# Multi-head graph attention layer over an edge list with sorted keys

A Trainium2 kernel in Tile, and a series of changes to it. Each change is traced through the code, then its result is given.

The kernel packs each edge into one numeric key, sorts the keys with min/max steps on the vector engine, and passes them through the DRAM buffers `skey1` and `skey2` so that each of 32 destination blocks gets 16 windows of 128 edges, one per group of 256 source nodes. For every block, `onehot` turns the window's fields into one-hot matrices, and `gather` multiplies them on the tensor engine with `xa` (source scores and features) and `adb` (identity and destination scores). The scalar engine takes exponentials, the vector engine forms weighted values, and `sums` accumulates numerators and denominators per destination in PSUM. `Finish` transposes these sums, projects them through `Wbd`, scales them by the inverse denominator and stores rows of `out`; the blocks are software-pipelined, so these stages run one or two blocks behind. Semaphores and slot reuse are generated from the recorded reads and writes of each tile, and an `If` branch accumulates over further windows when a group overflows.

## The inputs

The reference program's inputs, by name, type and shape:

~~~text
x: float32 [4096, 64]
edge_index: int32 [2, 50000]
weight: float32 [4, 64, 64]
att_src: float32 [4, 64]
att_dst: float32 [4, 64]
~~~

## The kernel

This version passes the check below. Parts that the changes do not touch are left out, as marked.

~~~python
import dataclasses
from contextlib import ExitStack
import numpy as np
import concourse.bass as bass
import concourse.tile as tile
from concourse import mybir
from concourse._compat import with_exitstack
from concourse.masks import make_identity
P = 128
ALPHA = 0.2
F32 = mybir.dt.float32
BF16 = mybir.dt.bfloat16
I32 = mybir.dt.int32
OP = mybir.AluOpType
ACTF = mybir.ActivationFunctionType
AX = mybir.AxisListType.X
PSUM = bass.MemoryType.PSUM
L = 512
RUN = 8
NR = P // RUN
RL = RUN * L
RUN1 = 4
SETS = RUN // RUN1 * 2
W1 = L // SETS
W2 = 128
BD = 128
FINE = 2
SOON = 13
WARM = 26
EARLY = 12
REST = 2
LATER = 34
KPAD = float(1 << 24)
LOW = 80
HIGH = 24
BLOCK = 1 << 15
HALF = 1 << 14
FIELD = ~0x7F80
def av(a, off, *dims):
    return dataclasses.replace(a, offset=a.offset + off, ap=[list(a.ap[0])] + [list(d) for d in dims])
@with_exitstack
def kernel_body(ctx: ExitStack, tc: tile.TileContext, x: bass.AP, edge_index: bass.AP,
                         weight: bass.AP, att_src: bass.AP, att_dst: bass.AP, out: bass.AP):
    nc = tc.nc
    V, S, G, T = nc.vector, nc.scalar, nc.gpsimd, nc.tensor
    N, Din = x.shape
    H, _, Dout = weight.shape
    E = edge_index.shape[1]
    NB = N // P
    ND = -(-N // BD)
    NI = -(-ND // 8)
    SG = N // NR
    C = H * Dout
    CW = C + H
    XC = Din + H
    assert (N, Din, H, Dout) == (4096, 64, 4, 64)
    E0, rem = divmod(E, P)
    EL = E0 + (rem > 0)
    assert EL <= L
    t64 = edge_index.tensor
    ei = dataclasses.replace(t64, shape=[t64.shape[0], t64.shape[1], 2], dtype=I32).ap()
    skey1 = nc.dram_tensor("gat_sorted1", (1, P * L + W1), F32).ap()
    skey2 = nc.dram_tensor("gat_sorted2", (1, P * L + W2), I32).ap()
    bin_dram = nc.dram_tensor("gat_bins", (8 * NI, NR, 2, W2), BF16).ap()
    cst = ctx.enter_context(tc.tile_pool(name="cst", bufs=1))
    order = ExitStack()
    order.enter_context(tc.manual_schedule())
    eS = cst.tile([P, EL, 2], I32)
    eD = cst.tile([P, EL, 2], I32)
    EH = EL // 2
    for e in (slice(0, EH), slice(EH, E0)):
        for t, k, eng in ((eS, 0, nc.sync), (eD, 1, nc.scalar)):
            eng.dma_start(out=t[:, e, :], in_=ei[k, 0:P * E0, :].rearrange("(p e) c -> p e c", p=P)[:, e, :])
    if rem:
# ... lines 75 to 79 left out
    pidx = cst.tile([P, 1], I32)
    G.iota(pidx[:], pattern=[[1, 1]], base=0, channel_multiplier=1)
    io = cst.tile([P, P], I32)
    G.iota(io[:], pattern=[[1, P]], base=0, channel_multiplier=0)
    ident = cst.tile([P, P], F32)
    make_identity(nc, ident[:])
    def bits(name, shift, mask):
        i = cst.tile([P, 1], I32, name=f"{name}_i")
        f = cst.tile([P, 1], F32, name=f"{name}_f")
        V.tensor_scalar(out=i[:], in0=pidx[:], scalar1=shift, scalar2=mask, op0=OP.logical_shift_right,
                        op1=OP.bitwise_and)
        G.tensor_copy(out=f[:], in_=i[:])
        return f
# ... lines 93 to 97 left out
    sig4 = cst.tile([P, 1], F32)
    G.tensor_tensor(out=sig4[:], in0=sj[0][:], in1=sj[1][:], op=OP.mult)
    sig8 = cst.tile([P, 1], F32)
    G.tensor_tensor(out=sig8[:], in0=sig4[:], in1=sj[2][:], op=OP.mult)
    ioF = cst.tile([P, P], F32)
    V.tensor_copy(out=ioF[:], in_=io[:])
    nb1 = cst.tile([P, NR + 1], F32)
# ... lines 105 to 112 left out
    mid = cst.tile([P, 2], F32)
    V.memset(mid[:, 0:1], 0.5 - N // 2)
    V.memset(mid[:, 1:2], upper)
    eps = cst.tile([P, 1], F32)
    G.memset(eps[:], 1e-8)
    ones = cst.tile([P, 1], F32)
    G.memset(ones[:], 1.0)
    goff = cst.tile([P, 1], F32)
    G.tensor_scalar(out=goff[:], in0=p8[:], scalar1=-float(SG * N), scalar2=None, op0=OP.mult)
    nb2 = cst.tile([P, ND + 1], F32)
# ... lines 123 to 125 left out
    pF = cst.tile([P, 2], F32)
    G.tensor_copy(out=pF[:, 0:1], in_=pidx[:])
    G.tensor_scalar(out=pF[:, 1:2], in0=pF[:, 0:1], scalar1=float(P), scalar2=None, op0=OP.add)
    off1 = cst.tile([P, SETS], F32)
# ... lines 130 to 132 left out
    off2 = cst.tile([P, 1], F32)
    G.tensor_scalar(out=off2[:], in0=pm16[:], scalar1=float(RL), scalar2=None, op0=OP.mult)
    boff = cst.tile([P, NI], F32)
    pg = cst.tile([P, 1], F32)
# ... lines 137 to 141 left out
    m16 = cst.tile([P, 16], F32)
    G.tensor_scalar(out=m16[:], in0=ioF[:, 0:16], scalar1=p8[:, 0:1], scalar2=None, op0=OP.is_equal)
    m8 = cst.tile([P, 8], F32)
    G.tensor_scalar(out=m8[:], in0=ioF[:, 0:8], scalar1=p16[:, 0:1], scalar2=None, op0=OP.is_equal)
    sel1 = cst.tile([P, SETS, P], F32)
# ... lines 147 to 149 left out
    sel2 = cst.tile([P, P], F32)
    G.tensor_scalar(out=sel2[:], in0=av(ioF[:], 0, [0, 8], [1, 16]), scalar1=p8[:, 0:1], scalar2=None,
                    op0=OP.is_equal)
    pad = cst.tile([1, W1], F32)
    G.memset(pad[:], KPAD)
    nc.gpsimd.dma_start(out=skey1[0:1, P * L:P * L + W1], in_=pad[:])
    padi = cst.tile([1, W2], I32)
    G.tensor_copy(out=padi[:], in_=pad[:, 0:W2])
    nc.gpsimd.dma_start(out=skey2[0:1, P * L:P * L + W2], in_=padi[:])
    identb = cst.tile([P, P], BF16)
    xa = cst.tile([P, NB, XC], BF16)
    AB = P + H
    adb = cst.tile([P, ND, AB], BF16)
    Wbd = cst.tile([P, 2, P], F32)
    wi1 = cst.tile([P, SETS], I32)
    ws1 = cst.tile([P, SETS], F32)
    we1 = cst.tile([P, SETS], F32)
    ws2 = cst.tile([P, NI], F32)
    we2 = cst.tile([P, NI], F32)
    over = cst.tile([1, 1], I32)
    long = cst.tile([P, 1], F32)
    most = cst.tile([1, 2], I32)
    class Sorter:
        def __init__(self, pool):
            self.a = [None, *(pool.tile([P, L], F32, name=n) for n in ("sA", "sB", "sZ", "sY"))]
        def begin(self, first):
            self.a[0] = first
            self.cur = 0
        def step(self, ring=4):
            s = self.a[self.cur]
            self.cur = self.cur % ring + 1
            return s, self.a[self.cur]
        def half(self, j, to=None):
            s, d = self.step()
            d = to or d
            h = 1 << j
            for o, op in ((0, OP.min), (h, OP.max)):
                V.tensor_tensor(out=av(d[:], o, [2 * h, L // (2 * h)], [1, h]),
                                in0=av(s[:], 0, [2 * h, L // (2 * h)], [1, h]),
                                in1=av(s[:], h, [2 * h, L // (2 * h)], [1, h]), op=op)
        def apart(self, j, width=L, cut=L // 2, right=False, at=0, mirror=False, opposed=False, ring=4, to=None):
            s, d = self.step(ring)
            d = to or d
            h = 1 << j
            n = width // (2 * h)
            whole = (0, [2 * h, n], [1, h])
            m = cut // (2 * h)
            if n > 1:
                parts = [(0, [2 * h, m], [1, h]), (2 * h * m, [2 * h, n - m], [1, h])]
            else:
                parts = [(0, [1, h // 2]), (h // 2, [1, h // 2])]
            if right and n > 1:
                parts.reverse()
            for (o, *dims), op in ((parts[0], OP.min), (whole, OP.max), (parts[1], OP.min)):
                low = at + o
                top = op == OP.max
                if mirror:
                    turned = [*dims[:-1], [-1, dims[-1][1]]]
                    i0 = o % (2 * h)
                    out = av(d[:], low + h * top, *dims)
                    in0 = av(s[:], low + h * top, *dims)
                    in1 = av(s[:], low - i0 + 2 * h - 1 - i0 - h * top, *turned)
                else:
                    out, in0, in1 = av(d[:], low + h * top, *dims), av(s[:], low, *dims), av(s[:], low + h, *dims)
                if opposed:
                    V.scalar_tensor_tensor(out=out, in0=in1, scalar=-1.0, in1=in0, op0=OP.mult, op1=op)
                else:
                    V.tensor_tensor(out=out, in0=in0, in1=in1, op=op)
        def pairs(self, alone):
            k = 8
            was = self.cur
            for at in (0, L // 2):
                self.cur = was
                self.apart(k - 1, L // 2, at=at, mirror=True)
                for j in range(k - 2, k - 1 - alone, -1):
                    self.apart(j, L // 2, L // 4, True, at)
            for j in range(k - 1 - alone, -1, -1):
                self.apart(j)
        def rows(self, first, n=L):
            w8 = -(-n // 8) * 8
            w128 = n // 128 * 128 if n % 128 <= 8 else L
            for k in range(first, 10):
                w = w8 if k <= 3 else w128 if k <= 7 else L
                if k <= 7:
                    for j in range(k - 1, -1, -1):
                        self.apart(j, w, 256 if k == 7 else 192, mirror=j == k - 1, ring=3)
                        if k == 4 and j == 2 and w < w8:
                            V.tensor_copy(out=self.a[1][:, w:w8], in_=self.a[3][:, w:w8])
                else:
                    self.apart(k - 1, w, mirror=True)
                    for j in range(k - 2, -1, -1):
                        self.apart(j, w if j > 6 else w128 if j > 2 else w8, right=k == 9)
                if k == 7:
                    assert self.cur == 1
        def turn(self, parts):
            s, d = self.step()
            w = L // parts
            for i in reversed(range(parts)):
                V.transpose(out=d[:, i * w:(i + 1) * w], in_=s[:, i * w:(i + 1) * w])
        def runs(self, size, then, to=None, fine=0, between=()):
            sig, levels = (sig4, 2) if size == 4 else (sig8, 3)
            s, z = self.step()
            y = self.step()[1]
            halves = (slice(L // 2, L), slice(0, L // 2))
            for c in halves:
                S.activation(out=y[:, c], in_=s[:, c], func=ACTF.Identity, scale=sig[:, 0:1])
            then()
            for c in reversed(halves):
                V.stream_shuffle(out=z[:, c], in_=s[:, c], mask=[p ^ 1 for p in range(32)])
            d = self.step()[1]
            for c in halves:
                V.scalar_tensor_tensor(out=d[:, c], in0=av(z[:], L - 1 - c.start, [-1, L // 2]), scalar=sig[:, 0:1],
                                       in1=y[:, c], op0=OP.mult, op1=OP.min)
            s, d = self.step()
            V.tensor_scalar(out=d[:], in0=s[:], scalar1=sj[0][:, 0:1], scalar2=None, op0=OP.mult)
            for m in range(1, levels):
                for j in range(8, -1, -1):
                    self.apart(j, right=True)
                self.turn(2)
                self.apart(m, right=True, opposed=True)
                for j in range(m - 1, -1, -1):
                    self.apart(j, right=True)
                self.turn(1)
            todo = list(between)
            for j in range(8, fine - 1, -1):
                if todo:
                    self.half(j, to=to if j == fine else None)
                    todo.pop(0)(self.a[self.cur])
                else:
                    self.apart(j, right=True, to=to if j == fine else None)
            assert not todo
            return to or self.a[self.cur]
    def store(skey, t):
        nc.sync.dma_start(out=skey[0, 0:P * L].rearrange("(p e) -> p e", p=P), in_=t[:])
    def below(pool, v, n, nbnd, nt, room):
        sgn = pool.tile([P, room + 1], F32, name="sgn")
        G.memset(sgn[:, 0:1], float(n))
        junk = pool.tile([P, n], F32, name="junk")
        todo = [lambda b=b: S.activation(out=junk[:], in_=v, func=ACTF.Sign, bias=nbnd[:, b:b + 1], scale=1.0,
                                         accum_out=sgn[:, b:b + 1]) for b in range(1, nt + 1)]
        if room > nt:
            todo.append(lambda: S.copy(out=sgn[:, nt + 1:room + 1], in_=av(sgn[:], nt, [0, room - nt])))
        return sgn, todo
    def counts(pp, sgn, nt, sels):
        ps = pp.tile([P, len(sels), nt + 1], F32, name="cnt_ps")
        for i, sel in enumerate(sels):
            T.matmul(out=ps[:, i, :], lhsT=sel, rhs=sgn[:], start=(i == 0), stop=True, skip_group_check=True)
        return ps
    def bounds(pool, ps):
        cnt = pool.tile([P, SETS, NR + 1], F32, name="cnt")
        pick = [pool.tile([P, SETS, NR], F32, name=f"pick{o}") for o in range(2)]
        sum = [pool.tile([P, SETS], F32, name=f"sum{o}") for o in range(2)]
        sides = (ws1, we1)
        steps = [lambda: V.tensor_scalar(out=cnt[:], in0=ps[:], scalar1=-0.5, scalar2=RUN1 * EL / 2, op0=OP.mult,
                                         op1=OP.add)]
        for f in (lambda o: V.tensor_tensor(out=pick[o][:], in0=cnt[:, :, o:o + NR],
                                            in1=av(m16[:], 0, [0, SETS], [1, NR]), op=OP.mult),
                  lambda o: V.tensor_reduce(out=sum[o][:], in_=pick[o][:], axis=AX, op=OP.add),
                  lambda o: V.tensor_tensor(out=sides[o][:], in0=sum[o][:], in1=off1[:], op=OP.add)):
            steps += [lambda f=f, o=o: f(o) for o in range(2)]
        steps.insert(-1, lambda: V.tensor_copy(out=wi1[:], in_=ws1[:]))
        for f in steps:
            f()
    class Stretches:
        def __init__(self, pool):
            self.cnt = pool.tile([P, 8 * NI + 1], F32, name="cnt")
            self.pick = [pool.tile([P, NI, 8], F32, name=f"pick{o}") for o in range(2)]
            self.sum = [pool.tile([P, NI], F32, name=f"sum{o}") for o in range(2)]
            self.at = [pool.tile([P, NI], I32, name=f"at{o}") for o in range(2)]
            self.to = [pool.tile([P, NI], I32, name=f"to{o}") for o in range(2)]
        def count(self):
            V.tensor_scalar(out=self.cnt[:], in0=self.ps[:, 0, :], scalar1=-0.5, scalar2=RUN * L / 2, op0=OP.mult,
                            op1=OP.add)
        def steps(self, o):
            up = o * ((1 << FINE) - 1)
            return (lambda: V.tensor_tensor(out=self.pick[o][:], in0=av(self.cnt[:], o, [8, NI], [1, 8]),
                                            in1=av(m8[:], 0, [0, NI], [1, 8]), op=OP.mult),
                    lambda: V.tensor_reduce(out=self.sum[o][:], in_=self.pick[o][:], axis=AX, op=OP.add),
                    lambda: V.tensor_scalar(out=self.at[o][:], in0=self.sum[o][:], scalar1=off2[:, 0:1],
                                            scalar2=float(up), op0=OP.add, op1=OP.add),
                    lambda: V.tensor_scalar(out=self.to[o][:], in0=self.at[o][:], scalar1=FINE, scalar2=FINE,
                                            op0=OP.logical_shift_right, op1=OP.logical_shift_left))
        def rest(self):
            return list(self.steps(1)) + [lambda t=t, i=i: V.tensor_copy(out=t[:], in_=i[:])
                                          for t, i in ((ws2, self.to[0]), (we2, self.to[1]))]
    def longest(pool, pp, k):
        ws, we = ((ws1, we1), (ws2, we2))[k]
        ps = pp.tile([1, P], F32, name=f"mx_ps{k}")
        mx = pool.tile([P, ws.shape[1]], F32, name=f"mx{k}")
        V.tensor_tensor(out=mx[:], in0=we[:], in1=ws[:], op=OP.subtract)
        mx1 = pool.tile([P, 1], F32, name=f"mxr{k}")
        V.tensor_reduce(out=mx1[:], in_=mx[:], axis=AX, op=OP.max)
        T.transpose(out=ps[:], in_=mx1[:], identity=ident[:])
        V.tensor_reduce(out=most[:, k:k + 1], in_=ps[:], axis=AX, op=OP.max)
    def excess(pool, win):
        side = 1 << FINE
        d = pool.tile([P, SETS + NI + 2 * NI * side], F32, name="over_d")
        mx = pool.tile([P, 1], F32, name="over_m")
# ... lines 348 to 357 left out
    def room(k, n):
        return nc.values_load(most[0:1, k:k + 1], min_val=0, max_val=RUN * n,
                              skip_runtime_bounds_check_because="a count of a run's edges")
    def fetch(pool, skey, start, n, to, what):
# ... lines 362 to 364 left out
        else:
            wi = pool.tile([P, w], I32, name=f"wi{what}")[:]
# ... lines 367 to 370 left out
    def group(pool, pp, start, between=(), busy=None, scores=None):
        fetch(pool, skey1, start, W1, raw, 1)
        kr = pool.tile([P, L], F32, name="kr")
# ... lines 374 to 381 left out
        st = Stretches(pool)
        def then():
            if between:
                for to, n in ((xa[:, :, 0:H], 0), (adb[:, :, P:AB], NB)):
                    S.copy(out=to, in_=scores[:, n:n + NB, :])
            for f in todo[SOON:]:
                f()
            if between:
                busy(EARLY, (sel2[:], sgn[:, WARM:WARM + 1]))
            st.ps = counts(pp, sgn, 8 * NI, [sel2[:]])
            if between:
                S.copy(out=adb[:, :, 0:P], in_=av(identb[:], 0, [0, ND], [1, P]))
                busy(LATER)
        ki = pool.tile([P, L], I32, name="ki")
        quiet = lambda keys: None
        store(skey2, so.runs(RUN, then, ki, FINE, [lambda keys: st.count(), *(between or (quiet, quiet)),
                                        *(lambda keys, f=f: f() for f in st.steps(0))]))
        return st
    def tables(pr, pps, scores):
        S.copy(out=identb[:], in_=ident[:])
        xf = pr.tile([P, NB, Din], F32)
        nc.scalar.dma_start(out=xf[:], in_=x.rearrange("(b p) d -> p b d", p=P))
        wS = pr.tile([Din, H, Dout], F32)
        nc.scalar.dma_start(out=wS[:], in_=weight.rearrange("h c o -> c h o"))
        attbd = pr.tile([P, 2, 4], F32)
        G.memset(attbd[:], 0.0)
        for h in range(H):
            for k, a in enumerate((att_src, att_dst)):
                nc.gpsimd.dma_start(out=attbd[(h % 2) * 64:(h % 2) * 64 + 64, h // 2, 2 * k + h % 2:2 * k + h % 2 + 1],
                                    in_=a[h:h + 1, :].rearrange("a o -> o a"))
        G.memset(Wbd[:], 0.0)
        for h in range(H):
            hh = h % 2
            nc.gpsimd.dma_start(out=Wbd[hh * 64:hh * 64 + 64, h // 2, hh * 64:hh * 64 + 64], in_=weight[h, :, :])
        uv = pr.tile([Din, 2, H], F32)
        for i in range(2):
            ps = pps.tile([P, Din], F32, tag="pp")
            T.transpose(out=ps[:], in_=wS[:, 2 * i:2 * i + 2, :], identity=ident[0:Din, 0:Din])
            wT = pr.tile([P, Din], F32, name=f"wT{i}")
            S.copy(out=wT[:], in_=ps[:])
            ps2 = pps.tile([Din, 4], F32, tag="pp")
            T.matmul(out=ps2[:], lhsT=wT[:], rhs=attbd[:, i, :], start=True, stop=True)
            S.copy(out=uv[:, :, 2 * i:2 * i + 2], in_=av(ps2[:], 0, [2, 2], [1, 2]))
        S.copy(out=xa[:, :, H:XC], in_=xf[:])
        xT = pr.tile([Din, N], F32)
        place = lambda n: 2 * n % N + 2 * n // N
        for q in range(NB // 4):
            ps = pps.tile([Din, 4, P], F32, tag="pp")
            for i in range(4):
                T.transpose(out=ps[:, i, :], in_=xf[:, 4 * q + i, :], identity=ident[:])
            S.copy(out=av(xT[:], place(4 * q * P), [2, 4 * P]), in_=av(ps[:], 0, [1, 4 * P]))
            if q == 3:
                yield
        assert NB == ND
        for k, nodes in enumerate((lambda b: av(xT[:], place(b * P), [2, P]), lambda b: xT[:, b * BD:(b + 1) * BD])):
            for b in range(NB):
                T.matmul(out=scores[:, k * NB + b, :], lhsT=nodes(b), rhs=uv[:, k, :], start=(k == 0 and b == 0), stop=True,
                         skip_group_check=True)
    NT = NR
    VW = Dout + 2
    AW = H * VW
    class Windows:
        def __init__(self, pool, start):
            self.win = pool.tile([P, NI, W2], I32, name="win")
            self.r = pool.tile([P, NI, W2], I32, name="r")
            self.t = pool.tile([P, NI, 2, W2], I32, name="t")
            self.tb = pool.tile([P, NI, 2, W2], BF16, name="tb")
            fetch(pool, skey2, start, W2, self.win[:].rearrange("p i e -> p (i e)"), 2)
        def unpack(self, i):
            t, tb = self.t[:, i], self.tb[:, i]
            r = self.r[:, i, :]
            V.tensor_scalar(out=r, in0=self.win[:, i, :], scalar1=boff[:, i:i + 1], scalar2=None, op0=OP.add)
            V.tensor_scalar(out=t[:, 1, :], in0=r, scalar1=7, scalar2=None, op0=OP.logical_shift_right)
            V.tensor_scalar(out=t[:, 0, :], in0=r, scalar1=FIELD, scalar2=None, op0=OP.bitwise_and)
            (G if i else V).tensor_copy(out=tb, in_=t)
            nc.sync.dma_start(out=bin_dram[8 * i:8 * i + 8].rearrange("b g k e -> (b g) k e"), in_=tb)
    CH = ((0, 6), (6, 6), (12, 4))
    AHEAD = 5
    S0 = P + H
    XW = 208
    PW = 256
    class Blocks:
        def __init__(self, ctx, sink):
            pool = lambda **kw: ctx.enter_context(tc.tile_pool(**kw))
# ... lines 466 to 473 left out
            self.narrow = sink.apart and [self.wp.tile([P, 3 * NT * W2], BF16, name=f"oh{i}") for i in range(2)]
        def clear(self):
            for oh in self.narrow:
                G.memset(av(oh[:], W2 + LOW, [2 * W2, NT], [1, W2 - LOW]), 0.0)
                G.memset(av(oh[:], 2 * NT * W2, [W2, NT], [1, HIGH]), 0.0)
        def load(self, b, parts=((0, NT),)):
            if b < ND:
                t = self.bcp.tile([P, 2 * NT * W2], BF16, name="bc")
                for t0, n in parts:
                    nc.sync.dma_start(out=t[:, t0 * PW:(t0 + n) * PW],
                                      in_=dataclasses.replace(bin_dram[b], offset=bin_dram[b].offset + t0 * PW,
                                                              ap=[[0, P], [1, n * PW]]))
                self.bc[b] = t
        def spread(self, b, c, tb, row, copy):
            if c == 0:
                self.bc[b] = self.bcp.tile([P, 2 * NT * W2], BF16, name="bc")
            t0, n = CH[c]
            ps = self.psx.tile([P, CH[0][1], PW], F32, name="ps")
            for i in range(n):
                T.matmul(out=ps[:, i, :], lhsT=av(identb[:], row(t0 + i), [0, P]), rhs=tb, start=(i % 2 == 0),
                         stop=True, skip_group_check=True)
            copy(out=self.bc[b][:, t0 * PW:(t0 + n) * PW], in_=av(ps[:], 0, [1, n * PW]))
        def onehot(self, b, t0=0, nt=NT, between=lambda: None):
            if b >= ND:
                between()
                return
            narrow = self.narrow and b > 0
            if t0 == 0:
                self.oh[b] = self.narrow[b % 2] if narrow else (self.wp if self.narrow else self.bp).tile(
                    [P, 3 * NT * W2], BF16, name="oh")
            oh, bc = self.oh[b], self.bc[b]
            lo, hi = (LOW, HIGH) if narrow else (W2, 0)
            e = (2 * t0 * W2, [2 * W2, nt], [1, W2 + lo])
            V.tensor_scalar(out=av(oh[:], *e), in0=av(bc[:], *e), scalar1=pF[:, 0:1], scalar2=None, op0=OP.is_equal)
            between()
            V.tensor_scalar(out=av(oh[:], (2 * NT + t0) * W2 + hi, [W2, nt], [1, W2 - hi]),
                            in0=av(bc[:], (2 * t0 + 1) * W2 + hi, [2 * W2, nt], [1, W2 - hi]),
                            scalar1=pF[:, 1:2], scalar2=None, op0=OP.is_equal)
        def gather(self, b, c, told=False):
            if b >= ND:
                return
            oh = self.oh[b]
            if c == 0:
                self.ex[b] = self.bp.tile([P, 2, H, NT, 2], BF16, name="ex")
                self.xs[b] = self.bp.tile([P, NT, XW], BF16, name="xs")
            ex, xs = self.ex[b], self.xs[b]
            t0, n = CH[c]
            ps = self.psx.tile([P, CH[0][1], PW], F32, name="ps")
            hot = lambda k: oh[:, k * W2:(k + 1) * W2]
            kinds = [lambda i, t, **how: T.matmul(out=ps[:, i, P:P + XC], lhsT=hot(2 * t + 1), rhs=xa[:, 2 * t, :], **how),
                     lambda i, t, **how: T.matmul(out=ps[:, i, 0:S0], lhsT=hot(2 * t), rhs=adb[:, b, :], **how),
                     lambda i, t, **how: T.matmul(out=ps[:, i, P:P + XC], lhsT=hot(2 * NT + t), rhs=xa[:, 2 * t + 1, :],
                                                  **how)]
            if c == 0 and b > 2:
                kinds = [kinds[0], kinds[2], kinds[1]]
            for i in range(n):
                for k in range(2):
                    kinds[k](i, t0 + i, start=(i % 2 == 0 and k == 0), stop=False, skip_group_check=True)
            for i in range(n):
                kinds[2](i, t0 + i, start=False, stop=True, skip_group_check=True)
            if told:
                assert n % 2 == 0 and n < CH[0][1]
                T.matmul(out=ps[0:1, n, 0:1], lhsT=long[:], rhs=ones[:], start=True, stop=True)
                V.tensor_scalar(out=over[:], in0=ps[0:1, n, 0:1], scalar1=0.5, scalar2=None, op0=OP.is_gt)
            for k, scale in enumerate((1.0, ALPHA)):
                S.activation(out=av(ex[:], 2 * (k * H * NT + t0), [2, n], [2 * NT, H], [1, 2]),
                             in_=av(ps[:], P, [PW, n], [1, H], [0, 2]), func=ACTF.Exp, scale=scale)
            S.copy(out=xs[:, t0:t0 + n, 0:P + XC], in_=ps[:, 0:n, 0:P + XC])
            if c == len(CH) - 1:
                self.oh.pop(b), self.bc.pop(b)
        def weights(self, b, t0=0, n=NT):
            if b >= ND:
                return
            ex = self.ex[b]
            if t0 == 0:
                self.val[b] = self.bp.tile([P, NT, AW], BF16, name="val")
            V.tensor_tensor(out=av(self.val[b][:], t0 * AW + Dout, [VW, H], [AW, n], [1, 2]),
                            in0=ex[:, 0, :, t0:t0 + n], in1=ex[:, 1, :, t0:t0 + n], op=OP.max)
            if t0 + n == NT:
                self.ex.pop(b)
        def values(self, b, t0=0, n=NT):
            xs, val = self.xs[b][:], self.val[b][:]
            self.full.add(b)
            V.tensor_tensor(out=av(val, t0 * AW, [VW, H * n], [1, Din]),
                            in0=av(xs, S0 + t0 * XW, [XW, n], [0, H], [1, Din]),
                            in1=av(val, t0 * AW + Dout, [VW, H * n], [0, Din // 2], [1, 2]), op=OP.mult)
        def product(self, b, c):
            self.weights(b, *CH[c])
            self.values(b, *CH[c])
        def lastly(self, b, c):
            t0, n = CH[c]
            xs, ex = self.xs[b], self.ex[b]
            if c == 0:
                self.wv[b] = []
                self.val[b] = self.bp.tile([P, NT, AW], BF16, name="val")[:].rearrange("p t c -> p (t c)")
            wv = self.wp.tile([P, H, n, 2], BF16, name=f"wv{c}")
            V.tensor_tensor(out=wv[:], in0=ex[:, 0, :, t0:t0 + n], in1=ex[:, 1, :, t0:t0 + n], op=OP.max)
            self.wv[b].append((wv, t0, n))
            V.tensor_tensor(out=av(self.val[b], t0 * C, [Dout, H], [C, n], [1, Din]),
                            in0=av(xs[:], S0 + t0 * XW, [0, H], [XW, n], [1, Din]),
                            in1=av(wv[:], 0, [2, H * n], [0, Din // 2], [1, 2]), op=OP.mult)
            if c == len(CH) - 1:
                self.ex.pop(b)
        def last(self, b):
            xs, val = self.xs[b], self.val[b]
            self.sink.project(b - 2)
            acc = self.psa.tile([P, L], F32, name="acc")[:, 0:H]
            ps = [self.psx.tile([P, CH[0][1], PW], F32, name="ps") for i in range(2)]
            to = [t[:, 0, 0:BD] for t in ps]
            for c, (wv, t0, n) in enumerate(self.wv[b]):
                end = c == len(CH) - 1
                for k in (0, 1, 2) if c == 0 else (2, 0, 1):
                    for t in range(t0, t0 + n):
                        how = dict(start=(t == 0), stop=(t == NT - 1), skip_group_check=True)
                        if k == 2:
                            T.matmul(out=acc, lhsT=xs[:, t, 0:P], rhs=av(wv[:], 2 * (t - t0), [2 * n, H]), **how)
                        else:
                            T.matmul(out=to[k], lhsT=val[:, t * C + k * P:t * C + (k + 1) * P], rhs=xs[:, t, 0:BD], **how)
                    if end:
                        self.sink.take_turned(b, acc if k == 2 else to[k], k * BD)
                    if end and k == 1:
                        self.sink.project(b - 1)
                    if c == 0 and k == 1:
                        self.sink.turn(b - 1)
                        self.sink.keep(b - 1)
                if c == 0:
                    self.lastly(b, len(CH) - 1)
                    self.sink.give(b - 2)
                    self.sink.invert(b - 1)
            self.sink.give(b - 1)
            self.sink.finish(b, [t[:, 2, 0:P] for t in ps], self.psa.tile([P, L], F32, name="wait", tag="acc")[:])
        def sums(self, b, t0=0, n=NT, between={}):
            xs, val = self.xs[b], self.val[b]
            if t0 == 0:
                self.acc = self.psa.tile([P, L], F32, name="acc")
            acc = self.acc[:]
            how = dict(skip_group_check=True)
            for t in range(t0, t0 + n):
                T.matmul(out=acc[:, 0:AW], lhsT=xs[:, t, 0:P], rhs=val[:, t, :], start=(t == 0), stop=(t == NT - 1),
                         **how)
                if t in between:
                    between[t]()
            if t0 + n == NT:
                self.sink.take(b, acc[:, 0:AW])
                self.val.pop(b), self.xs.pop(b)
        def start(self):
            for c in range(len(CH)):
                self.gather(0, c)
            self.onehot(1)
            self.weights(0)
        def run(self, first=0, also={}, checks=()):
# ... lines 625 to 627 left out
            for b in range(first, ND):
                apart = self.sink.apart and b == ND - 2
                if self.sink.apart and b == ND - 1:
                    self.last(b)
                    continue
                self.load(b + 4, CH if self.sink.apart and b == ND // 2 else ((0, NT),))
                if b not in self.full:
                    for t0, n in ((0, CH[2][0]), CH[2]):
                        self.values(b, t0, n)
                        if t0 == 0:
                            self.sink.invert(b - 2)
                for c in range(2):
                    self.gather(b + 1, c)
                self.sink.turn(b - 1)
                self.sink.project(b - 2)
                self.onehot(b + 2)
                if checks:
                    checks.pop(0)()
                self.sums(b, 0, AHEAD)
                if apart:
                    self.sink.give(b - 2)
                    self.sink.keep(b - 1)
                self.gather(b + 1, 2, told=b == told)
                if apart:
                    self.sink.invert(b - 1)
                    self.lastly(b + 1, 0)
                else:
                    self.weights(b + 1)
                    self.sink.give(b - 2)
                    self.sink.keep(b - 1)
                self.sums(b, AHEAD, NT - AHEAD)
                if apart:
                    self.lastly(b + 1, 1)
                if b in also:
                    also[b]()
    class Finish:
        def __init__(self, ctx):
            self.apart = True
            self.den, self.sum, self.aT, self.inv = {}, {}, {}, {}
            self.fp = ctx.enter_context(tc.tile_pool(name="fin", bufs=2))
            self.psf = ctx.enter_context(tc.tile_pool(name="ps_f", bufs=1, space=PSUM))
            self.pt = None
        def take(self, b, acc):
            self.sum[b] = self.fp.tile([P, C], F32, name="sum")
            S.copy(out=self.sum[b][:], in_=av(acc, 0, [VW, H], [1, Dout]))
            self.den[b] = self.fp.tile([P, H], F32, name="den")
            S.activation(out=self.den[b][:], in_=av(acc, Dout, [VW, H]), func=ACTF.Identity, bias=eps[:, 0:1])
        def turn(self, b):
            if b not in self.sum:
                return
            if self.pt is None:
                self.pt = self.psf.tile([P, 2 * C], F32, name="pt", tag="pf")
            for k in range(2):
                T.transpose(out=self.pt[:, C + k * P:C + (k + 1) * P],
                            in_=self.sum[b][:, k * P:(k + 1) * P], identity=ident[:])
            self.turned = b
        def keep(self, b):
            if b not in self.sum:
                return
            assert self.turned == b
            self.sum.pop(b)
            self.aT[b] = self.fp.tile([P, C], F32, name="aT")
            S.copy(out=self.aT[b][:], in_=self.pt[:, C:2 * C])
        def project(self, b):
            for k in range(2):
                if b in self.aT:
                    T.matmul(out=self.pt[:, k * P:(k + 1) * P], lhsT=self.aT[b][:, k * P:(k + 1) * P],
                             rhs=Wbd[:, k, :], start=True, stop=True, skip_group_check=True)
        def invert(self, b):
            if b not in self.den:
                return
            self.inv[b] = self.fp.tile([P, H], F32, name="inv")
            V.reciprocal(out=self.inv[b][:], in_=self.den.pop(b)[:])
        def scaled(self, b, res, pf, h, n):
            V.tensor_tensor(out=res[:, h:h + n], in0=av(pf, 0, [Dout, n], [1, Dout]),
                            in1=av(self.inv[b][:], h, [1, n], [0, Dout]), op=OP.mult)
        def store(self, b, res):
            nc.sync.dma_start(out=out.rearrange("(c b a) e -> b a c e", c=2, b=ND)[b],
                              in_=res[:].rearrange("p h o -> p (h o)"))
        def give(self, b):
            if b not in self.aT:
                return
            self.aT.pop(b)
            res = self.fp.tile([P, H, Dout], F32, name="res", bufs=3)
            self.scaled(b, res, self.pt[:, 0:C], 0, H)
            self.store(b, res)
        def take_turned(self, b, acc, at):
            n = acc.shape[-1]
            if n == H:
                self.den[b] = self.fp.tile([P, H], F32, name="den")
                S.activation(out=self.den[b][:], in_=acc, func=ACTF.Identity, bias=eps[:, 0:1])
                return
            part = self.fp.tile([P, n], F32, name=f"part{at}")
            S.copy(out=part[:], in_=acc)
            self.aT.setdefault(b, []).append(part[:])
        def finish(self, b, to, wait):
            self.invert(b)
            res = self.fp.tile([P, H, Dout], F32, name="res", bufs=3)
# ... lines 726 to 729 left out
            hold, held = res[:].rearrange("p h o -> p (h o)")[:, P:C], self.fp.tile([P, 1], F32, name="held")
            T.matmul(out=wait[:, 0:1], lhsT=hold, rhs=hold[:, 0:1], start=True, stop=True)
            V.tensor_copy(out=held[:], in_=wait[:, 0:1])
            for _ in range(REST):
                T.matmul(out=wait[:, P:2 * P], lhsT=identb[:], rhs=identb[:], start=True, stop=True)
            T.matmul(out=wait[0:1, 1:2], lhsT=held[:], rhs=held[:], start=True, stop=True)
            V.tensor_copy(out=self.fp.tile([1, 1], F32, name="held")[:], in_=wait[0:1, 1:2])
    class Total:
        def __init__(self, total):
            self.apart = False
            self.total = total
        def take(self, b, acc):
            V.tensor_tensor(out=self.total[:, b, :], in0=acc, in1=self.total[:, b, :], op=OP.add)
        def turn(self, b):
            pass
        def keep(self, b):
            pass
        def project(self, b):
            pass
        def invert(self, b):
            pass
        def give(self, b):
            pass
    def advance(pool, ws, we, w, what):
        n = ws.shape[1]
        at = pool.tile([P, n], F32, name=f"at{what}")
        gone = pool.tile([P, n], F32, name=f"gone{what}")
# ... lines 757 to 762 left out
    key = cst.tile([P, L], F32)
    raw = cst.tile([P, L], F32)
    so = Sorter(cst)
    first = ExitStack()
    so1 = first.enter_context(tc.tile_pool(name="sort1", bufs=1))
    pr = first.enter_context(tc.tile_pool(name="pre", bufs=1))
    blocks = Blocks(first, Finish(first))
    class Lent:
        def __init__(self, pool, tag):
            self.pool, self.tag = pool, tag
        def tile(self, shape, dt, name="lent", tag=None):
            return self.pool.tile(shape, dt, name=name, tag=self.tag)
    few = Lent(blocks.sink.psf, "pf")
    scores = blocks.psa.tile([P, NB + ND, H], F32, name="scores", tag="acc")
    sli = so1.tile([P, EL], I32)
    dli = so1.tile([P, EL], I32)
    uF = so1.tile([P, EL], F32)
    dF = so1.tile([P, EL], F32)
    kF = so1.tile([P, EL], F32)
# ... lines 782 to 803 left out
    left, right = keyed(0, EH), keyed(EH, EL - EH)
    for f in (*left[:4], right[0], left[4], right[1], left[5], *right[2:]):
        f()
    cps = counts(few, sgn, NR, [sel1[:, i, :] for i in range(SETS)])
    rest = tables(pr, Lent(blocks.psx, "ps"), scores)
    next(rest)
    blocks.clear()
    so.rows(1, EL)
    store(skey1, so.runs(RUN1, lambda: next(rest, None)))
    bounds(so1, cps)
    with first as st:
        so2 = st.enter_context(tc.tile_pool(name="sort2", bufs=1))
        def busy(n, behind=None):
            t = blocks.psa.tile([P, L], F32, name="warm", tag="acc")
            if behind:
                T.matmul(out=t[:, 0:1], lhsT=behind[0], rhs=behind[1], start=True, stop=True)
            for i in range(n):
                T.matmul(out=t[:], lhsT=identb[:], rhs=av(identb[:], 0, [0, 4], [1, P]), start=True, stop=True)
        kb0 = so2.tile([P, W2], I32)
        t0 = so2.tile([P, 2, W2], I32)
        tb0 = so2.tile([P, 2, W2], BF16)
        def relative(keys):
            V.tensor_scalar(out=kb0[:], in0=keys[:, 0:W2], scalar1=goff[:, 0:1], scalar2=None, op0=OP.add)
        def split(keys):
            V.tensor_scalar(out=t0[:, 0, :], in0=kb0[:], scalar1=FIELD, scalar2=None, op0=OP.bitwise_and)
            V.tensor_scalar(out=t0[:, 1, :], in0=kb0[:], scalar1=7, scalar2=None, op0=OP.logical_shift_right)
            S.copy(out=tb0[:], in_=t0[:])
            for c in range(len(CH)):
                blocks.spread(0, c, tb0[:], lambda t: RUN * t, S.copy)
                if c:
                    busy(4 - c)
# ... lines 835 to 869 left out
    with tc.If(again[0] > 0, label="done"):
        with tc.tile_pool(name="all", bufs=1) as al:
            with tc.tile_pool(name="pp2", bufs=1, space=PSUM) as pp2:
                longest(al, pp2, 0)
            n1 = room(0, EL)
            total = al.tile([P, ND, AW], F32)
            V.memset(total[:], 0.0)
            with tc.For_i(0, n1, W1):
                at1 = advance(al, ws1, we1, W1, 1)
                with tc.tile_pool(name="sort3", bufs=1) as so3, tc.tile_pool(name="pp3", bufs=1, space=PSUM) as pp3:
# ... lines 880 to 883 left out
                with tc.For_i(0, m2, W2):
                    with ExitStack() as st:
                        win = Windows(st.enter_context(tc.tile_pool(name="win", bufs=1)), advance(al, ws2, we2, W2, 2)[:])
# ... lines 887 to 894 left out
            with ExitStack() as st:
                fin = Finish(st)
                for b in range(ND):
                    fin.take(b, total[:, b, :])
                    fin.turn(b)
                    fin.keep(b)
                    fin.project(b)
                    fin.invert(b)
                    fin.give(b)
_INS = ['x', 'edge_index', 'weight', 'att_src', 'att_dst']
_OUTS = [((4096, 256), 'float32')]
def kernel(**inputs):
# ... lines 907 to 913 left out
    for name in _INS:
# ... lines 915 to 918 left out
        args.append(nc.dram_tensor(f"in_{name}_dram", a.shape, _mybir.dt.from_np(a.dtype), kind="ExternalInput").ap())
    for i, (shape, dtype) in enumerate(_OUTS):
        dt = _mybir.dt.from_np(_np.dtype(dtype))
        args.append(nc.dram_tensor(f"out_{i}_dram", shape, dt, kind="ExternalOutput").ap())
# ... lines 923 to 928 left out
~~~

## The check

Each version is built for the chip and then run in the instruction-level simulator with its race detector on. The run must end, and the outputs must be finite and agree with the reference within bounds. A version can fail by a data race (a PSUM bank conflict among them), a semaphore race, a deadlock, NaN or inf, wrong values, a read of memory that it has not written, or a refusal by the build. The simulator fills memory that was never written with NaN and refuses most reads of bytes that still belong to an earlier tile. Tile gives a tile its slot at its first write; tiles of one tag take their slots in the order in which the code first writes them, while other ready work may be reordered; a deadlock over slots is found when the kernel is built.

## Change 1, to the kernel above

~~~diff
--- before.py
+++ after.py
@@ -520,9 +520,9 @@
             t0, n = CH[c]
             ps = self.psx.tile([P, CH[0][1], PW], F32, name="ps")
             hot = lambda k: oh[:, k * W2:(k + 1) * W2]
-            kinds = [lambda i, t, **how: T.matmul(out=ps[:, i, P:P + XC], lhsT=hot(2 * t + 1), rhs=xa[:, 2 * t, :], **how),
+            kinds = [lambda i, t, **how: T.matmul(out=ps[:, i, P:P + XC], lhsT=hot(2 * t + 1), rhs=xa[:, t, :], **how),
                      lambda i, t, **how: T.matmul(out=ps[:, i, 0:S0], lhsT=hot(2 * t), rhs=adb[:, b, :], **how),
-                     lambda i, t, **how: T.matmul(out=ps[:, i, P:P + XC], lhsT=hot(2 * NT + t), rhs=xa[:, 2 * t + 1, :],
+                     lambda i, t, **how: T.matmul(out=ps[:, i, P:P + XC], lhsT=hot(2 * NT + t), rhs=xa[:, NR + t, :],
                                                   **how)]
             if c == 0 and b > 2:
                 kinds = [kinds[0], kinds[2], kinds[1]]
@@ -702,8 +702,7 @@
             V.tensor_tensor(out=res[:, h:h + n], in0=av(pf, 0, [Dout, n], [1, Dout]),
                             in1=av(self.inv[b][:], h, [1, n], [0, Dout]), op=OP.mult)
         def store(self, b, res):
-            nc.sync.dma_start(out=out.rearrange("(c b a) e -> b a c e", c=2, b=ND)[b],
-                              in_=res[:].rearrange("p h o -> p (h o)"))
+            nc.sync.dma_start(out=out[b * BD:(b + 1) * BD, :], in_=res[:].rearrange("p h o -> p (h o)"))
         def give(self, b):
             if b not in self.aT:
                 return
~~~

The change makes `gather` take blocks `t` and `NR + t` of `xa` for window `t`, and makes `store` write 128 consecutive rows of `out` per block. Two things are to be checked: whether `xa[:, t, :]` and `xa[:, NR + t, :]` hold the nodes that `hot(2 * t + 1)` and `hot(2 * NT + t)` select, and whether partition `p` of `res` belongs to node `b * BD + p`.

`xf` is loaded through `x.rearrange("(b p) d -> p b d", p=P)`, so `xa[p, j, :]` is node 128 * j + p. `onehot` compares a window's second field with p for `hot(2 * t + 1)` and with p + 128 for `hot(2 * NT + t)`, so the field is an offset s among the `SG = N // NR` = 256 nodes of a group. Keys, `unpack` and `onehot` are untouched; offset s of window t still means node 256 * t + s, held in blocks 2t and 2t + 1. Offset 0 of window 1 now meets block 1, node 128 instead of 256, and offset 128 of window 0 meets block 16, node 2048 instead of 128. Only 2 of the 32 lookups keep their block.

`place(n)` puts node 2048 in column 1 of `xT`, so partition 1 of block 0 is destination 2048. The replaced pattern sent it to row 2048; the new one writes row 1. This second fault acts after `gather` has already mixed in features of wrong nodes. Output rows hold other nodes' sums.

Verdict: it gives wrong values.

Result: the version gave wrong values.

~~~text
output 0 (4096, 256): relative error 1.415e+00 (under 2e-2 is asked for); farthest at (1596, 2): 0.07941848039627075 for -0.42971542477607727
~~~

## Change 2, to the kernel above

~~~diff
--- before.py
+++ after.py
@@ -591,11 +591,10 @@
                             T.matmul(out=to[k], lhsT=val[:, t * C + k * P:t * C + (k + 1) * P], rhs=xs[:, t, 0:BD], **how)
                     if end:
                         self.sink.take_turned(b, acc if k == 2 else to[k], k * BD)
-                    if end and k == 1:
+                    if end and k == 0:
                         self.sink.project(b - 1)
                     if c == 0 and k == 1:
                         self.sink.turn(b - 1)
-                        self.sink.keep(b - 1)
                 if c == 0:
                     self.lastly(b, len(CH) - 1)
                     self.sink.give(b - 2)
@@ -634,28 +633,20 @@
                 if b not in self.full:
                     for t0, n in ((0, CH[2][0]), CH[2]):
                         self.values(b, t0, n)
-                        if t0 == 0:
-                            self.sink.invert(b - 2)
                 for c in range(2):
                     self.gather(b + 1, c)
-                self.sink.turn(b - 1)
                 self.sink.project(b - 2)
-                self.onehot(b + 2)
+                self.onehot(b + 2, between=lambda: self.sink.give(b - 2))
                 if checks:
                     checks.pop(0)()
                 self.sums(b, 0, AHEAD)
+                self.gather(b + 1, 2, told=b == told)
+                if not apart:
+                    self.weights(b + 1)
+                self.sink.invert(b - 1)
                 if apart:
-                    self.sink.give(b - 2)
-                    self.sink.keep(b - 1)
-                self.gather(b + 1, 2, told=b == told)
-                if apart:
-                    self.sink.invert(b - 1)
                     self.lastly(b + 1, 0)
-                else:
-                    self.weights(b + 1)
-                    self.sink.give(b - 2)
-                    self.sink.keep(b - 1)
-                self.sums(b, AHEAD, NT - AHEAD)
+                self.sums(b, AHEAD, NT - AHEAD, between={11: lambda: self.sink.turn(b - 1, 0), 13: lambda: self.sink.turn(b - 1, 1)})
                 if apart:
                     self.lastly(b + 1, 1)
                 if b in also:
@@ -672,22 +663,18 @@
             S.copy(out=self.sum[b][:], in_=av(acc, 0, [VW, H], [1, Dout]))
             self.den[b] = self.fp.tile([P, H], F32, name="den")
             S.activation(out=self.den[b][:], in_=av(acc, Dout, [VW, H]), func=ACTF.Identity, bias=eps[:, 0:1])
-        def turn(self, b):
+        def turn(self, b, *halves):
             if b not in self.sum:
                 return
             if self.pt is None:
                 self.pt = self.psf.tile([P, 2 * C], F32, name="pt", tag="pf")
-            for k in range(2):
+            for k in halves or (0, 1):
                 T.transpose(out=self.pt[:, C + k * P:C + (k + 1) * P],
                             in_=self.sum[b][:, k * P:(k + 1) * P], identity=ident[:])
-            self.turned = b
-        def keep(self, b):
-            if b not in self.sum:
-                return
-            assert self.turned == b
-            self.sum.pop(b)
-            self.aT[b] = self.fp.tile([P, C], F32, name="aT")
-            S.copy(out=self.aT[b][:], in_=self.pt[:, C:2 * C])
+            if 1 in (halves or (1,)):
+                self.sum.pop(b)
+                self.aT[b] = self.fp.tile([P, C], F32, name="aT")
+                S.copy(out=self.aT[b][:], in_=self.pt[:, C:2 * C])
         def project(self, b):
             for k in range(2):
                 if b in self.aT:
@@ -740,9 +727,7 @@
             self.total = total
         def take(self, b, acc):
             V.tensor_tensor(out=self.total[:, b, :], in0=acc, in1=self.total[:, b, :], op=OP.add)
-        def turn(self, b):
-            pass
-        def keep(self, b):
+        def turn(self, b, *halves):
             pass
         def project(self, b):
             pass
@@ -897,7 +882,6 @@
                 for b in range(ND):
                     fin.take(b, total[:, b, :])
                     fin.turn(b)
-                    fin.keep(b)
                     fin.project(b)
                     fin.invert(b)
                     fin.give(b)
~~~

The change folds `keep` into `turn`, lets `turn` run in halves inside `sums`, and moves `invert`, `give` and `project` to other points of `run` and `last`. Two things are to be checked: whether `aT` and `inv` of a block are written before `project` and `give` use them on every path, and whether `scaled` reads `pt[:, 0:C]` before a later `project` overwrites it.

Iteration b of `run`, for b below 31, finishes `sums` with `take(b)`, which writes `sum[b]` and `den[b]`. Iteration b + 1 inverts `den[b]`, transposes half 0 at t = 11, and at t = 13 transposes half 1 and copies both into `aT[b]`; with halves (0,) the test `1 in (halves or (1,))` is false. Iteration b + 2 projects and gives block b. `onehot` calls `between()` even for block 32, so block 28 is given. In `last(31)`, `project(29)` uses `aT[29]` from iteration 30, `turn(30)` does both halves, `invert(30)` follows, then `project(30)` and `give(30)`. The fallback loop keeps take, turn, project, invert, give, and `Total.turn` accepts `*halves`. Every tile is written before its use.

`give(b - 2)` reads `pt[:, 0:C]` in the iteration that projected it; the next `project` comes one iteration later, or in `last` after `give(29)`, and the tracked read holds it back. Transposes write only `pt[:, C:2 * C]`; clearing written-bits leaves data intact, as the Trainium skill's page "PSUM — Partial Sum Buffer" states.

Verdict: it passes the check.

Result: the version passed the check.

## Change 3, on top of change 2

~~~diff
--- before.py
+++ after.py
@@ -62,6 +62,7 @@
     skey1 = nc.dram_tensor("gat_sorted1", (1, P * L + W1), F32).ap()
     skey2 = nc.dram_tensor("gat_sorted2", (1, P * L + W2), I32).ap()
     bin_dram = nc.dram_tensor("gat_bins", (8 * NI, NR, 2, W2), BF16).ap()
+    still = nc.dram_tensor("gat_still", (1, 8), F32).ap()
     cst = ctx.enter_context(tc.tile_pool(name="cst", bufs=1))
     order = ExitStack()
     order.enter_context(tc.manual_schedule())
@@ -156,6 +157,15 @@
     padi = cst.tile([1, W2], I32)
     G.tensor_copy(out=padi[:], in_=pad[:, 0:W2])
     nc.gpsimd.dma_start(out=skey2[0:1, P * L:P * L + W2], in_=padi[:])
+    nc.gpsimd.dma_start(out=still[:, :], in_=pad[:, 0:8])
+    none = cst.tile([P, 1], F32)
+    none_i = cst.tile([P, 1], I32)
+    hush = cst.tile([P, 1], F32)
+    def ahead(keys):
+        G.tensor_scalar(out=none[:], in0=keys[:, 0:1], scalar1=0.0, scalar2=None, op0=OP.mult)
+        G.tensor_copy(out=none_i[:], in_=none[:])
+        G.indirect_dma_start(out=hush[:], out_offset=None, in_=still[:, :],
+                             in_offset=bass.IndirectOffsetOnAxis(ap=none_i[:], axis=1))
     identb = cst.tile([P, P], BF16)
     xa = cst.tile([P, NB, XC], BF16)
     AB = P + H
@@ -179,9 +189,8 @@
             s = self.a[self.cur]
             self.cur = self.cur % ring + 1
             return s, self.a[self.cur]
-        def half(self, j, to=None):
+        def half(self, j):
             s, d = self.step()
-            d = to or d
             h = 1 << j
             for o, op in ((0, OP.min), (h, OP.max)):
                 V.tensor_tensor(out=av(d[:], o, [2 * h, L // (2 * h)], [1, h]),
@@ -246,7 +255,7 @@
             w = L // parts
             for i in reversed(range(parts)):
                 V.transpose(out=d[:, i * w:(i + 1) * w], in_=s[:, i * w:(i + 1) * w])
-        def runs(self, size, then, to=None, fine=0, between=()):
+        def runs(self, size, then, skey, to=None, fine=0, between=()):
             sig, levels = (sig4, 2) if size == 4 else (sig8, 3)
             s, z = self.step()
             y = self.step()[1]
@@ -271,16 +280,26 @@
                     self.apart(j, right=True)
                 self.turn(1)
             todo = list(between)
-            for j in range(8, fine - 1, -1):
+            for j in range(8, fine, -1):
                 if todo:
-                    self.half(j, to=to if j == fine else None)
+                    self.half(j)
                     todo.pop(0)(self.a[self.cur])
                 else:
-                    self.apart(j, right=True, to=to if j == fine else None)
-            assert not todo
-            return to or self.a[self.cur]
-    def store(skey, t):
-        nc.sync.dma_start(out=skey[0, 0:P * L].rearrange("(p e) -> p e", p=P), in_=t[:])
+                    self.apart(j, right=True)
+                if j == fine + 3:
+                    ahead(self.a[self.cur])
+            s, d = self.step()
+            d, h = to or d, 1 << fine
+            for c in (L // 2, 0):
+                for o, op in ((0, OP.min), (h, OP.max)):
+                    V.tensor_tensor(out=av(d[:], c + o, [2 * h, L // (4 * h)], [1, h]),
+                                    in0=av(s[:], c, [2 * h, L // (4 * h)], [1, h]),
+                                    in1=av(s[:], c + h, [2 * h, L // (4 * h)], [1, h]), op=op)
+                store(skey, d, c)
+            for f in todo:
+                f(d)
+    def store(skey, t, c):
+        nc.sync.dma_start(out=skey[0, 0:P * L].rearrange("(p e) -> p e", p=P)[:, c:c + L // 2], in_=t[:, c:c + L // 2])
     def below(pool, v, n, nbnd, nt, room):
         sgn = pool.tile([P, room + 1], F32, name="sgn")
         G.memset(sgn[:, 0:1], float(n))
@@ -394,13 +413,14 @@
                 busy(LATER)
         ki = pool.tile([P, L], I32, name="ki")
         quiet = lambda keys: None
-        store(skey2, so.runs(RUN, then, ki, FINE, [lambda keys: st.count(), *(between or (quiet, quiet)),
-                                        *(lambda keys, f=f: f() for f in st.steps(0))]))
+        so.runs(RUN, then, skey2, ki, FINE, [lambda keys: st.count(), *(between or (quiet, quiet)),
+                                        *(lambda keys, f=f: f() for f in st.steps(0))])
         return st
     def tables(pr, pps, scores):
         S.copy(out=identb[:], in_=ident[:])
         xf = pr.tile([P, NB, Din], F32)
-        nc.scalar.dma_start(out=xf[:], in_=x.rearrange("(b p) d -> p b d", p=P))
+        nc.scalar.dma_start(out=xf[:].rearrange("p (u g) d -> p u (g d)", u=2),
+                            in_=x.rearrange("(u p g) d -> p u (g d)", u=2, g=NR))
         wS = pr.tile([Din, H, Dout], F32)
         nc.scalar.dma_start(out=wS[:], in_=weight.rearrange("h c o -> c h o"))
         attbd = pr.tile([P, 2, 4], F32)
@@ -424,16 +444,16 @@
             S.copy(out=uv[:, :, 2 * i:2 * i + 2], in_=av(ps2[:], 0, [2, 2], [1, 2]))
         S.copy(out=xa[:, :, H:XC], in_=xf[:])
         xT = pr.tile([Din, N], F32)
-        place = lambda n: 2 * n % N + 2 * n // N
+        place = lambda j: j // NR * NR * P + j % NR
         for q in range(NB // 4):
             ps = pps.tile([Din, 4, P], F32, tag="pp")
             for i in range(4):
                 T.transpose(out=ps[:, i, :], in_=xf[:, 4 * q + i, :], identity=ident[:])
-            S.copy(out=av(xT[:], place(4 * q * P), [2, 4 * P]), in_=av(ps[:], 0, [1, 4 * P]))
+            S.copy(out=av(xT[:], place(4 * q), [1, 4], [NR, P]), in_=ps[:])
             if q == 3:
                 yield
         assert NB == ND
-        for k, nodes in enumerate((lambda b: av(xT[:], place(b * P), [2, P]), lambda b: xT[:, b * BD:(b + 1) * BD])):
+        for k, nodes in enumerate((lambda b: av(xT[:], place(b), [NR, P]), lambda b: xT[:, b * BD:(b + 1) * BD])):
             for b in range(NB):
                 T.matmul(out=scores[:, k * NB + b, :], lhsT=nodes(b), rhs=uv[:, k, :], start=(k == 0 and b == 0), stop=True,
                          skip_group_check=True)
@@ -794,7 +814,7 @@
     next(rest)
     blocks.clear()
     so.rows(1, EL)
-    store(skey1, so.runs(RUN1, lambda: next(rest, None)))
+    so.runs(RUN1, lambda: next(rest, None), skey1)
     bounds(so1, cps)
     with first as st:
         so2 = st.enter_context(tc.tile_pool(name="sort2", bufs=1))
~~~

The change splits the last sorting step and its store into halves, adds an indirect read of `still`, and reorders nodes in `xf` and `xT`. Two things are to be checked: whether the node order of `xa` and `xT` is the one that the keys, `gather` and `Finish.store` use, and whether each half of `d` is complete when `store` sends it to `skey`.

The new load gives `xf[p, 16 * u + g]` node 2048 * u + 16 * p + g, and `xa` copies that order. `place(j)` plus stride `NR` then puts node n in column n of `xT`, so `scores[:, b, :]` agrees with `xa[:, b, :]`. But `gather` still pairs window t with `xa[:, 2 * t, :]` and `xa[:, 2 * t + 1, :]`, and keys, `unpack` and `onehot` are unchanged. In the version it starts from, block j holds nodes 128 * j + p, so offset s of window t means node 256 * t + s. Now offset 1 of window 0 selects node 16, and offset 128 selects node 1. Edges carry features of wrong nodes.

A second fault lies in the destination scores: block b now has nodes 128 * b + p, while `Finish.store` sends partition 2a + c to row 2048 * c + 64 * b + a. It disturbs only the weights; the wrong features decide.

Each half of `d` has its min and max written over 256 columns before `store(skey, d, c)`, so that place holds. The output sums are of other nodes.

Verdict: it gives wrong values.

Result: the version gave wrong values.

~~~text
output 0 (4096, 256): relative error 1.411e+00 (under 2e-2 is asked for); farthest at (1596, 2): 0.12875567376613617 for -0.42971542477607727
~~~

## Change 4, on top of change 2

~~~diff
--- before.py
+++ after.py
@@ -62,6 +62,7 @@
     skey1 = nc.dram_tensor("gat_sorted1", (1, P * L + W1), F32).ap()
     skey2 = nc.dram_tensor("gat_sorted2", (1, P * L + W2), I32).ap()
     bin_dram = nc.dram_tensor("gat_bins", (8 * NI, NR, 2, W2), BF16).ap()
+    still = nc.dram_tensor("gat_still", (1, 8), F32).ap()
     cst = ctx.enter_context(tc.tile_pool(name="cst", bufs=1))
     order = ExitStack()
     order.enter_context(tc.manual_schedule())
@@ -156,6 +157,15 @@
     padi = cst.tile([1, W2], I32)
     G.tensor_copy(out=padi[:], in_=pad[:, 0:W2])
     nc.gpsimd.dma_start(out=skey2[0:1, P * L:P * L + W2], in_=padi[:])
+    nc.gpsimd.dma_start(out=still[:, :], in_=pad[:, 0:8])
+    none = cst.tile([P, 1], F32)
+    none_i = cst.tile([P, 1], I32)
+    hush = cst.tile([P, 1], F32)
+    def ahead(keys):
+        G.tensor_scalar(out=none[:], in0=keys[:, 0:1], scalar1=0.0, scalar2=None, op0=OP.mult)
+        G.tensor_copy(out=none_i[:], in_=none[:])
+        G.indirect_dma_start(out=hush[:], out_offset=None, in_=still[:, :],
+                             in_offset=bass.IndirectOffsetOnAxis(ap=none_i[:], axis=1))
     identb = cst.tile([P, P], BF16)
     xa = cst.tile([P, NB, XC], BF16)
     AB = P + H
@@ -179,9 +189,8 @@
             s = self.a[self.cur]
             self.cur = self.cur % ring + 1
             return s, self.a[self.cur]
-        def half(self, j, to=None):
+        def half(self, j):
             s, d = self.step()
-            d = to or d
             h = 1 << j
             for o, op in ((0, OP.min), (h, OP.max)):
                 V.tensor_tensor(out=av(d[:], o, [2 * h, L // (2 * h)], [1, h]),
@@ -246,7 +255,7 @@
             w = L // parts
             for i in reversed(range(parts)):
                 V.transpose(out=d[:, i * w:(i + 1) * w], in_=s[:, i * w:(i + 1) * w])
-        def runs(self, size, then, to=None, fine=0, between=()):
+        def runs(self, size, then, skey, to=None, fine=0, between=()):
             sig, levels = (sig4, 2) if size == 4 else (sig8, 3)
             s, z = self.step()
             y = self.step()[1]
@@ -271,16 +280,26 @@
                     self.apart(j, right=True)
                 self.turn(1)
             todo = list(between)
-            for j in range(8, fine - 1, -1):
+            for j in range(8, fine, -1):
                 if todo:
-                    self.half(j, to=to if j == fine else None)
+                    self.half(j)
                     todo.pop(0)(self.a[self.cur])
                 else:
-                    self.apart(j, right=True, to=to if j == fine else None)
-            assert not todo
-            return to or self.a[self.cur]
-    def store(skey, t):
-        nc.sync.dma_start(out=skey[0, 0:P * L].rearrange("(p e) -> p e", p=P), in_=t[:])
+                    self.apart(j, right=True)
+                if j == fine + 3:
+                    ahead(self.a[self.cur])
+            s, d = self.step()
+            d, h = to or d, 1 << fine
+            for c in (L // 2, 0):
+                for o, op in ((0, OP.min), (h, OP.max)):
+                    V.tensor_tensor(out=av(d[:], c + o, [2 * h, L // (4 * h)], [1, h]),
+                                    in0=av(s[:], c, [2 * h, L // (4 * h)], [1, h]),
+                                    in1=av(s[:], c + h, [2 * h, L // (4 * h)], [1, h]), op=op)
+                store(skey, d, c)
+            for f in todo:
+                f(d)
+    def store(skey, t, c):
+        nc.sync.dma_start(out=skey[0, 0:P * L].rearrange("(p e) -> p e", p=P)[:, c:c + L // 2], in_=t[:, c:c + L // 2])
     def below(pool, v, n, nbnd, nt, room):
         sgn = pool.tile([P, room + 1], F32, name="sgn")
         G.memset(sgn[:, 0:1], float(n))
@@ -394,8 +413,8 @@
                 busy(LATER)
         ki = pool.tile([P, L], I32, name="ki")
         quiet = lambda keys: None
-        store(skey2, so.runs(RUN, then, ki, FINE, [lambda keys: st.count(), *(between or (quiet, quiet)),
-                                        *(lambda keys, f=f: f() for f in st.steps(0))]))
+        so.runs(RUN, then, skey2, ki, FINE, [lambda keys: st.count(), *(between or (quiet, quiet)),
+                                        *(lambda keys, f=f: f() for f in st.steps(0))])
         return st
     def tables(pr, pps, scores):
         S.copy(out=identb[:], in_=ident[:])
@@ -794,7 +813,7 @@
     next(rest)
     blocks.clear()
     so.rows(1, EL)
-    store(skey1, so.runs(RUN1, lambda: next(rest, None)))
+    so.runs(RUN1, lambda: next(rest, None), skey1)
     bounds(so1, cps)
     with first as st:
         so2 = st.enter_context(tc.tile_pool(name="sort2", bufs=1))
~~~

The change splits the last step of `runs` and its store into two column halves, runs leftover `between` work after them, and adds `ahead`, an indirect read of `still`. Two things are to be checked: whether `none_i` and `still` hold valid, written values when `ahead` gathers into `hush`, and whether the two stores together send every column of `d` after its min and max are written.

`pad` is memset to `KPAD` over 128 columns, and its first 8 are sent to `still`, filling all of it. `ahead` runs at j = 5 for `FINE` = 2 and at j = 3 for fine 0, after that level's min and max have written every column of its output. Column 0 holds finite keys, so `none` is zero and `none_i` is index 0, inside the 8 elements. The recorded write of `still` makes the gather wait for the first DMA's completion. No later printed step consumes `hush`.

In the last step each c covers L // (4 * h) groups of 2 * h columns, which is 256; min fills the lower h of each group, max the upper h. `store(skey, d, c)` follows both and sends columns c to c + 255, so c = 256 and c = 0 send all 512 once. `s` and `d` are different tiles. `group` passes 7 callbacks, the loop from 8 to 3 pops 6, and the last, which computes `self.to[0]`, runs in `f(d)` before `group` returns.

Verdict: it passes the check.

Result: the version passed the check.
